# A change to a kernel

A Trainium2 kernel in Tile for eight cores. Each change is traced through the code before it is run; then its result is given, and at the end why.

## The inputs

From the reference program:

~~~python
D_MODEL = 1024
BATCH = 1
SEQ = 256
DEPTH = 2
CHUNK = 64
Q_BLOCK = 128
HEAD_DIM = 64
FOX_HEADS = 8
FOX_DIM = FOX_HEADS * HEAD_DIM
GLA_HEADS = 4
GLA_DK = 64
GLA_DV = 128
GLA_QK = GLA_HEADS * GLA_DK
GLA_V = GLA_HEADS * GLA_DV
GLA_RANK = 16
GLA_TAU = 16.0
MIX_WIDTH = FOX_DIM + GLA_V
IN_COLS = 3 * FOX_DIM + FOX_HEADS + 2 * GLA_QK + 2 * GLA_V + GLA_RANK
S5_GROUP = 16
S5_GROUPS = D_MODEL // S5_GROUP
S5_STATE = 64
D_FF = 2816
N_EXPERTS = 8
TOP_K = 2
EXPERT_FF = 2816
N_EVEN = (DEPTH + 1) // 2
N_ODD = DEPTH // 2
EPS = 1e-6
kernel_name = "fox_gla_s5_moe_adaln_hybrid"
~~~

The reference program's inputs, by name, type and shape, before any split over the cores:

~~~text
x: bfloat16 [1, 256, 1024]
c: bfloat16 [1, 1024]
e_norm_mix: bfloat16 [1, 1024]
e_mod_mix_w: bfloat16 [1, 1024, 3072]
e_mod_mix_b: bfloat16 [1, 3072]
e_w_in: bfloat16 [1, 1024, 3096]
e_fox_fb: bfloat16 [1, 8]
e_gla_w2: bfloat16 [1, 16, 256]
e_gla_b2: bfloat16 [1, 256]
e_gla_norm: bfloat16 [1, 128]
e_w_o: bfloat16 [1, 1024, 1024]
e_norm_ffn: bfloat16 [1, 1024]
e_mod_ffn_w: bfloat16 [1, 1024, 3072]
e_mod_ffn_b: bfloat16 [1, 3072]
e_ffn_gate: bfloat16 [1, 1024, 2816]
e_ffn_up: bfloat16 [1, 1024, 2816]
e_ffn_down: bfloat16 [1, 2816, 1024]
o_norm_mix: bfloat16 [1, 1024]
o_mod_mix_w: bfloat16 [1, 1024, 3072]
o_mod_mix_b: bfloat16 [1, 3072]
o_w_in: bfloat16 [1, 1024, 1024]
o_lam_re: bfloat16 [1, 64, 64]
o_lam_im: bfloat16 [1, 64, 64]
o_log_dt: bfloat16 [1, 64]
o_b_re: bfloat16 [1, 64, 64, 16]
o_b_im: bfloat16 [1, 64, 64, 16]
o_c_re: bfloat16 [1, 64, 16, 64]
o_c_im: bfloat16 [1, 64, 16, 64]
o_d_skip: bfloat16 [1, 1024]
o_w_glu: bfloat16 [1, 1024, 1024]
o_w_o: bfloat16 [1, 1024, 1024]
o_norm_ffn: bfloat16 [1, 1024]
o_mod_ffn_w: bfloat16 [1, 1024, 3072]
o_mod_ffn_b: bfloat16 [1, 3072]
o_router: bfloat16 [1, 1024, 8]
o_exp_gate: bfloat16 [1, 8, 1024, 2816]
o_exp_up: bfloat16 [1, 8, 1024, 2816]
o_exp_down: bfloat16 [1, 8, 2816, 1024]
final_norm: bfloat16 [1024]
~~~

## The kernel

This version passes the check below. Parts that the changes do not touch are left out, as marked.

~~~python
import math
import numpy as np
import concourse.bass as bass
from concourse import mybir
ALL = ("core_a", "core_b", "hbm")
GROUPS = [list(range(8))]
EPS = 1e-6
L = 8
NCH = 32
def input_shard_spec():
    col = (None, ALL)
    return {
        "e_norm_mix": col, "e_norm_ffn": col, "o_norm_mix": col, "o_norm_ffn": col,
        "o_d_skip": col, "final_norm": (ALL,),
        "e_w_o": (None, None, ALL), "o_w_in": (None, None, ALL),
        "o_w_glu": (None, None, ALL), "o_w_o": (None, None, ALL),
        "e_ffn_gate": (None, None, ALL), "e_ffn_up": (None, None, ALL),
        "e_ffn_down": (None, ALL, None),
        "e_fox_fb": col,
        "o_lam_re": (None, ALL, None), "o_lam_im": (None, ALL, None), "o_log_dt": col,
        "o_b_re": (None, ALL, None, None), "o_b_im": (None, ALL, None, None),
        "o_c_re": (None, ALL, None, None), "o_c_im": (None, ALL, None, None),
# ... lines 23 to 26 left out
def kernel(tc, ins, outs):
    nc = tc.nc
    dt = mybir.dt
    f32, f16, bf16, i32 = dt.float32, dt.float16, dt.bfloat16, dt.int32
    A = mybir.ActivationFunctionType
    O = mybir.AluOpType
    X = mybir.AxisListType
    V, S, G, T, SP = nc.vector, nc.scalar, nc.gpsimd, nc.tensor, nc.sync
    uid = [0]
    def nm(p="t"):
        uid[0] += 1
        return f"{p}{uid[0]}"
    pid = SP.partition_id()
    import contextlib
    with contextlib.ExitStack() as stack:
# ... lines 42 to 44 left out
        rxp = stack.enter_context(tc.sbuf_pool(name="rx", bufs=2))
# ... lines 46 to 48 left out
        def open_pool(name, side="left", bufs=1):
            st = contextlib.ExitStack()
            pools[name] = (st, st.enter_context(tc.sbuf_pool(name=name, bufs=bufs, side=side, reuse_waits="tile")))
            return pools[name][1]
        def close_pool(name):
            pools[name][0].close()
        phase = [None]
        def C(shape, d=f32, n="c"):
            x = nm(n)
            return cp.tile(shape, d, name=x, tag=x)
        def W(shape, d=f32, tag=None):
            x = nm("w")
            return phase[0].tile(shape, d, name=x, tag=tag or x)
        def PS(tag, d=f32, cols=512):
            return psp.tile([128, cols], d, name=nm("ps"), tag=tag)
        def mm(out, lhsT, rhs, start, stop):
            return T.matmul(out, lhsT=lhsT, rhs=rhs, start=start, stop=stop, skip_group_check=True)
        def table(name):
            S.preload_act_table_set(name)
        act = S.activation
        def raw(t):
            return t[:].bitcast(dt.uint16) if t.dtype == f16 else t[:]
        def broadcast(pairs):
            with tc.collective(replica_groups=GROUPS, shared_outs=[d[:] for d, _ in pairs], sems=len(pairs)) as cc:
                ns = [cc.remote_dma_broadcast_einops(raw(d), raw(s_), remote_sem=cc.sems[i],
                                                     repeat="R p f -> S p R f")
                      for i, (d, s_) in enumerate(pairs)]
                for i, (d, _) in enumerate(pairs):
                    cc.wait_inc(cc.sems[i], ns[i], acquire=[d[:]])
        WL = 264
        def exchange(mh, ml):
            hh = rxp.tile([128, 8, mh.shape[1]], f16, name=nm("hh"), tag="rxh")
            hl = rxp.tile([128, 8, ml.shape[1]], f16, name=nm("hl"), tag="rxl")
            broadcast([(hh, mh), (hl, ml)])
            return hh, hl
        def alltoall(src, dst):
            with tc.collective(replica_groups=GROUPS, shared_outs=[dst[:]], sems=1) as cc:
                n = cc.remote_dma_broadcast_einops(dst[:], src[:], remote_sem=cc.sems[0],
                                                   rearrange="R P S F -> S P R F")
                cc.wait_inc(cc.sems[0], n, acquire=[dst[:]])
# ... lines 89 to 92 left out
        def P(pool, shape, d=f32):
            x = nm("p")
            return pool.tile(shape, d, name=x, tag=x)
        def Q5(shape, d=f32, tag=None):
            x = nm("q")
            return (pools["ffn"][1] if "ffn" in pools else ffnw).tile(shape, d, name=x, tag=tag or x)
        def S5(shape, d=f32, tag=None):
            x = nm("s")
            return s5p.tile(shape, d, name=x, tag=tag or x)
        table("natural_log_exp_and_others")
        win = ins["e_w_in"][0]
        def load_mod_w(name):
            w = mwp.tile([128, 8, 3, 128], bf16, name=nm("mw"), tag="mw")
            b = C([128, 3], bf16)
            h = (w, b, name)
            for s in range(2):
                load_mod_slice(h, s)
            SP.dma_start(out=b[:], in_=ins[name + "_b"][0].rearrange("(s n) -> n s", s=3)[bass.ds(pid * 128, 128), :])
            return h
        def load_mod_slice(h, s):
            w, _, name = h
            SP.dma_start(out=w[:, :, s, :], in_=ins[name + "_w"][0, :, bass.ds(pid * 128 + s * 1024, 128)]
                         .rearrange("(k p) n -> p k n", p=128))
        def vec(name):
            v = C([128, 1], bf16)
            ap = ins[name][:] if name == "final_norm" else ins[name][0]
            SP.dma_start(out=v[:], in_=ap.unsqueeze(1))
            return v
        def load_win(dst, off, n):
            SP.dma_start(out=dst, in_=win[:, bass.ds(off, n)].rearrange("(k p) n -> p k n", p=128))
        def load_sq(dst, name):
            SP.dma_start(out=dst[:], in_=ins[name][0].rearrange("(k p) n -> p k n", p=128))
        def hold(dst, after):
            V.tensor_copy(out=dst, in_=after)
# ... lines 127 to 160 left out
        BA = Q5([128, 2, L, 4, 32], f16)
        CA = S5([128, 2, 4, L + 1, 32], f16)
        BB = Q5([128, 2, 4, 32], f16)
        KT = S5([128, L, 128], f16)
# ... lines 165 to 171 left out
        onesb = C([128, 128], bf16)
        V.memset(onesb[:], 1.0)
        c32 = W([128, 8])
        V.tensor_copy(out=c32[:], in_=ccol[:])
        ce = W([128, 8])
        V.tensor_scalar(out=ce[:], in0=c32[:], scalar1=-80.0, scalar2=None, op0=O.max)
# ... lines 178 to 183 left out
        V.tensor_copy(out=sc16[:, :, 0], in_=sc32[:])
        V.tensor_tensor(out=sc16[:, :, 1], in0=sc32[:], in1=sc16[:, :, 0], op=O.subtract)
        def mods_mm(h):
            w, b, _ = h
            p = PS("m")
            for s in range(2):
                for k in range(8):
                    mm(p[:, 2 * s:2 * s + 2], w[:, k, s, :], sc16[:, k, :], k == 0, k == 7)
            return p
        def mods_fin(h, p, normw):
            _, b, _ = h
            b1 = C([128, 1])
            V.tensor_scalar(out=b1[:], in0=b[:, 1:2], scalar1=1.0, scalar2=None, op0=O.add)
            t = C([128, 2])
            V.tensor_reduce(out=t[:], in_=p[:, 0:4].rearrange("p (s h) -> p s h", h=2), axis=X.X, op=O.add)
            a = C([128, 1])
            V.scalar_tensor_tensor(out=a[:], in0=t[:, 1:2], scalar=b1[:], in1=normw[:], op0=O.add, op1=O.mult)
            m = C([128, 1])
            V.tensor_tensor(out=m[:], in0=t[:, 0:1], in1=b[:, 0:1], op=O.add)
            return m, a
        def gate_mm(h):
            w, b, _ = h
            p = PS("m")
            for k in range(8):
                mm(p[:, 0:2], w[:, k, 2, :], sc16[:, k, :], k == 0, k == 7)
            return p
        def gate_fin(h, p):
            m = C([128, 1])
            V.tensor_reduce(out=m[:], in_=p[:, 0:2], axis=X.X, op=O.add)
            V.tensor_tensor(out=m[:], in0=m[:], in1=h[1][:, 2:3], op=O.add)
            return m
        def hilo2(mh, ml, src, scale=None):
            if scale is None:
                S.copy(out=mh[:], in_=src)
                V.tensor_tensor(out=ml[:, 0:256], in0=src, in1=mh[:], op=O.subtract)
            else:
                act(out=mh[:], in_=src, func=A.Copy, scale=scale)
                V.scalar_tensor_tensor(out=ml[:, 0:256], in0=src, scalar=scale, in1=mh[:], op0=O.mult,
                                       op1=O.subtract)
        def rstd_of(out, ss, n):
            act(out=out, in_=ss, func=A.Ln, scale=1.0 / n, bias=epsc[64:128, :])
            act(out=out, in_=out, func=A.Exp, scale=-0.5)
        def rstd_small(out, ss, n):
            V.tensor_scalar(out=out, in0=ss, scalar1=1.0 / n, scalar2=EPS, op0=O.mult, op1=O.add)
            G.tensor_tensor(out=out, in0=out, in1=nhalf[:], op=O.pow)
        wz = C([128, 512], bf16)
        V.memset(wz[:], 0.0)
        def warm(n, tag="m"):
            p = PS(tag) if n else None
            for _ in range(n):
                mm(p[:], wz[:, 0:128], wz[:], True, True)
# ... lines 235 to 238 left out
        V.scalar_tensor_tensor(out=sq2[:], in0=xfull[:, 1, :], scalar=1.0, in1=xfull[:, 1, :],
                               op0=O.mult, op1=O.mult, accum_out=ssx[:, 1:2])
# ... lines 241 to 244 left out
        V.tensor_copy(out=identb[:], in_=ident[:])
# ... lines 246 to 258 left out
        V.tensor_scalar(out=h32[:], in0=pt[:, 0:256], scalar1=a_mix[:], scalar2=m_mix[:], op0=O.mult, op1=O.add)
        V.tensor_tensor(out=ml1[:], in0=h32[:], in1=mh1[:], op=O.subtract)
# ... lines 261 to 267 left out
        iota = C([128, 128])
        G.iota(iota[:], pattern=[[1, 128]], base=0, channel_multiplier=0,
               allow_small_or_imprecise_dtypes=True)
        trib = C([128, 128], bf16)
# ... lines 272 to 275 left out
        def load_two(dst, src):
            for two in range(2):
                SP.dma_start(out=dst[two * 64:two * 64 + 64], in_=src[two])
# ... lines 279 to 308 left out
        V.tensor_copy(out=xT[:], in_=ptx[:, 0:256])
        identh = C([128, 128], f16)
        V.tensor_copy(out=identh[:], in_=ident[:])
# ... lines 312 to 317 left out
        BAT = S5([128, 2 * L, 128], f16)
        def shift_cols(ml, m):
            V.tensor_copy(out=ml[:, 256:257], in_=m[:, 0:1])
            V.tensor_tensor(out=ml[:, 257:258], in0=m[:, 0:1], in1=ml[:, 256:257], op=O.subtract)
        def proj(p, wt, rows, h, n=256):
            for i in range(2):
                for k in range(8):
                    mm(p[0:rows, 0:n], wt[:, k, 0:rows], h[i][:, k, 0:n], i == 0 and k == 0, i == 1 and k == 7)
# ... lines 326 to 328 left out
        S.copy(out=glr[:, 0, :], in_=pC[0:16, 0:256])
        V.tensor_tensor(out=glr[:, 1, :], in0=pC[0:16, 0:256], in1=glr[:, 0, :], op=O.subtract)
# ... lines 331 to 341 left out
        V.tensor_scalar(out=gc[g6, :], in0=pC[g6, 0:256], scalar1=-80.0, scalar2=None, op0=O.max)
        act(out=lat[g6, :], in_=pL[g6, 0:256], func=A.Abs, bias=b2[g6, :])
        act(out=lat[g6, :], in_=lat[g6, :], func=A.Exp, scale=-1.0)
        V.tensor_scalar(out=la[g6, :], in0=pL[g6, 0:256], scalar1=b2[g6, :], scalar2=0.0, op0=O.add, op1=O.min)
# ... lines 346 to 348 left out
        V.tensor_tensor(out=la[g6, :], in0=la[g6, :], in1=lat[g6, :], op=O.subtract)
        act(out=lt[f1, :], in_=pC[f1, 0:256], func=A.Abs, bias=fb[f1, :])
        V.tensor_tensor_scan(out=bcum[g6, :], data0=onesr[g6, :], data1=la[g6, :], initial=0.0,
                             op0=O.mult, op1=O.add)
        act(out=lt[f1, :], in_=lt[f1, :], func=A.Exp, scale=-1.0)
        act(out=lt[f1, :], in_=lt[f1, :], func=A.Ln, bias=1.0)
        NK = 4 * (L + 1)
        NB = 4 * NCH
# ... lines 357 to 366 left out
        TWO_PI_HI, TWO_PI_LO, MAGIC = 6.28125, 2 * math.pi - 6.28125, 12582912.0
        def reduce_angle(t, n):
            qf_ = Q5([128, n])
            G.tensor_scalar(out=qf_[:], in0=t, scalar1=1.0 / (2 * math.pi), scalar2=MAGIC, op0=O.mult, op1=O.add)
            G.tensor_scalar(out=qf_[:], in0=qf_[:], scalar1=-MAGIC, scalar2=None, op0=O.add)
            qh = Q5([128, n])
            for c in (-TWO_PI_HI, -TWO_PI_LO):
                G.tensor_scalar(out=qh[:], in0=qf_[:], scalar1=c, scalar2=None, op0=O.mult)
                G.tensor_add(t, t, qh[:])
            G.tensor_scalar(out=t, in0=t, scalar1=3.1415925, scalar2=-3.1415925, op0=O.min, op1=O.max)
# ... lines 377 to 396 left out
        V.tensor_scalar(out=nref[g6, 0:3], in0=bcum[g6, 63:192:64], scalar1=-T16, scalar2=None, op0=O.mult)
        V.tensor_scalar(out=pref[g6, 0:3], in0=bcum[g6, 63:192:64], scalar1=T16, scalar2=None, op0=O.mult)
        V.tensor_scalar(out=lf[f1, :], in0=pC[f1, 0:256], scalar1=fb[f1, :], scalar2=0.0, op0=O.add, op1=O.min)
# ... lines 400 to 407 left out
        BIG = 1e26
        kf = W([64, 256], f16)
        V.tensor_tensor(out=lf[f1, :], in0=lf[f1, :], in1=lt[f1, :], op=O.subtract)
# ... lines 411 to 414 left out
        V.tensor_tensor(out=qg[g6, 256:384], in0=eq[g6, 256:384], in1=pA[g6, 128:256], op=O.mult)
        V.tensor_tensor(out=kg[g6, 256:384], in0=ek[g6, 256:384], in1=pB[g6, 0:128], op=O.mult)
        act(out=qf[:], in_=pA[0:64, 0:256], func=A.Copy, scale=0.125)
        S.copy(out=kf[:], in_=pB[0:64, 0:256])
        V.tensor_tensor_scan(out=cum[f1, :], data0=onesr[f1, :], data1=lf[f1, :], initial=0.0,
                             op0=O.mult, op1=O.subtract)
        chi, clo = W([128, 256], f16), W([128, 256], f16)
        V.tensor_scalar(out=chi[f1, :], in0=cum[f1, :], scalar1=0.0625, scalar2=None, op0=O.mult)
        V.scalar_tensor_tensor(out=clo[f1, :], in0=cum[f1, :], scalar=0.0625, in1=chi[f1, :], op0=O.mult,
                               op1=O.subtract)
# ... lines 425 to 461 left out
        V.tensor_tensor(out=aT[:, 0:256], in0=pG[:, 0:256], in1=mc[:], op=O.mult)
        V.tensor_tensor(out=aT[:, 256:384], in0=pG[:, 256:384], in1=mc[:, 0:128], op=O.mult)
# ... lines 464 to 473 left out
        V.tensor_tensor(out=sg[g6, :], in0=eg[g6, :], in1=gc[g6, :], op=O.mult)
# ... lines 475 to 492 left out
        V.tensor_copy(out=pTs[:], in_=pT[:, 0:384])
        mix = W([128, 256])
        V.scalar_tensor_tensor(out=mix[g6, :], in0=pO[g6, 0:256], scalar=gn[g6, :], in1=sg[g6, :],
                               op0=O.mult, op1=O.mult)
        pF = PS("g")
        mm(pF[0:64, 0:256], vf[:, 0, :], pTs[:, 0:256], True, False)
        mm(pF[0:64, 128:256], vf[:, 1, :], pTs[:, 256:384], False, True)
        V.tensor_tensor(out=mix[g6, :], in0=mix[g6, :], in1=rg[g6, :], op=O.mult)
        m_ffn, a_ffn = mods_fin(mw_ffn, pmf, nw_ffn)
        V.memset(ml2[:, 258:WL], 0.0)
        shift_cols(ml2, m_ffn)
        S.copy(out=mh2[g6, :], in_=mix[g6, :])
        S.copy(out=mh2[0:64, :], in_=pF[0:64, 0:256])
        V.tensor_tensor(out=ml2[g6, 0:256], in0=mix[g6, :], in1=mh2[g6, :], op=O.subtract)
        V.tensor_tensor(out=ml2[0:64, 0:256], in0=pF[0:64, 0:256], in1=mh2[0:64, :], op=O.subtract)
        warm(2, "u")
        pgmix, pms5 = gate_mm(mw_mix), mods_mm(mw_s5)
# ... lines 510 to 532 left out
        V.tensor_scalar(out=trig[:, 1, :], in0=shalf[:], scalar1=-2.0, scalar2=1.0, op0=O.mult, op1=O.add)
# ... lines 534 to 538 left out
        def tables():
            for h in range(2):
                V.tensor_copy(out=cc2[:, h, :], in_=trig[:, 1, NK:])
            V.tensor_copy(out=ss2[:, 0, :], in_=trig[:, 0, NK:])
            V.tensor_scalar(out=ss2[:, 1, :], in0=trig[:, 0, NK:], scalar1=-1.0, scalar2=None, op0=O.mult)
            V.tensor_copy(out=rho[:], in_=mag[:, :, L:L + 1].to_broadcast([128, 4, NCH]))
            V.memset(rho[:, :, 0:1], 0.0)
        def norm_message(a, shm, early=False):
            mh, ml = C([128, 260 if early else 256], f16), C([128, WL], f16)
            sqt = C([128, 256], bf16)
            act(out=mh[:, 0:256], in_=xT[:], func=A.Copy, scale=a[:])
            V.tensor_tensor(out=sqt[:], in0=xT[:], in1=xT[:], op=O.mult)
            pss = PS("m")
            for i in range(2):
                mm(pss[:, i:i + 1], sqt[:, i * 128:(i + 1) * 128], onesb[:, 0:1], True, True)
            V.memset(ml[:, 256:WL], 0.0)
            if shm is not None:
                shift_cols(ml, shm)
            V.tensor_copy(out=mh[:, 256:260].bitcast(f32) if early else ml[:, 260:264].bitcast(f32), in_=pss[:, 0:2])
            V.scalar_tensor_tensor(out=ml[:, 0:256], in0=xT[:], scalar=a[:], in1=mh[:, 0:256], op0=O.mult,
                                   op1=O.subtract)
            return mh, ml
        def rstd_bcast(rx, early=False):
            ss = C([128, 2])
            V.tensor_reduce(out=ss[:], in_=(rx[0][:, :, 256:260] if early else rx[1][:, :, 260:264]).bitcast(f32).rearrange("p r i -> p i r"),
                            axis=X.X, op=O.add)
            r = C([128, 2])
            rstd_small(r[:], ss[:], 1024.0)
            dg = C([128, 2, 128])
            V.tensor_tensor(out=dg[:], in0=ident[:].unsqueeze(1).to_broadcast([128, 2, 128]),
                            in1=r[:].unsqueeze(2).to_broadcast([128, 2, 128]), op=O.mult)
            return dg
        def rstd_mm(dg):
            p = PS("m")
            mm(p[:, 0:256], ones[:], dg[:].rearrange("p i t -> p (i t)"), True, True)
            rb = C([128, 256])
            S.copy(out=rb[:], in_=p[:, 0:256])
            return rb
        def slab(tag, wt, src):
            p = PS(tag)
            proj(p, wt, 128, src)
            return p
        py = slab("y", wo, h2)
        V.scalar_tensor_tensor(out=xT[:], in0=py[:, 0:256], scalar=g_mix[:], in1=xT[:], op0=O.mult, op1=O.add)
# ... lines 583 to 585 left out
        def bias_mm(p, off, wt):
            for f in range(3):
                for k in range(8):
                    mm(p[:, off + 2 * f:off + 2 * f + 2], wt[:, k, f * 128:(f + 1) * 128], h2[1][:, k, 256:258],
                       k == 0, k == 7)
# ... lines 591 to 600 left out
        slot = [0]
        def expert_load(n, after):
            for i in range(n):
# ... lines 604 to 606 left out
                slot[0] += 1
                pool = wgp if n_ < 11 else pools["expu" if n_ < 22 else "expd" if n_ < 31 else "expd2"][1]
                shape = [128, 2, 1024] if which == "d" else [128, 8, 256]
                t = pool.tile(shape, bf16, name=f"W{which}{q}", tag=f"W{which}{q}")
                lst.append(t)
                if i == 0:
                    hold(t[0:1, 0, 0:1], after)
                src = es[which][:, 2 * q:2 * q + 2, :] if which == "d" else es[which][:, :, q * 256:(q + 1) * 256]
                SP.dma_start(out=t[:], in_=src)
        wi5, wgl, wo5 = S5([128, 8, 128], bf16), S5([128, 8, 128], bf16), S5([128, 8, 128], bf16)
# ... lines 617 to 635 left out
        eh = C([128, 8])
        SP.dma_start(out=eh[:], in_=eh8[bass.ds(pid, 1), :].to_broadcast([128, 8]))
        expert_load(2, ml3[0:1, 0:1])
        def cmul_parts(ar, ai, cr_, ci_, shape):
            t = [Q5(shape) for i in range(4)]
            return t, [lambda e: e.tensor_mul(t[0][:], ar, cr_), lambda e: e.tensor_mul(t[1][:], ai, ci_),
                       lambda e: e.tensor_mul(t[2][:], ar, ci_), lambda e: e.tensor_mul(t[3][:], ai, cr_)]
        sh = [128, 4, L + 1, 16]
        tCA, mCA = cmul_parts(pre_[:].unsqueeze(3).to_broadcast(sh), pim_[:].unsqueeze(3).to_broadcast(sh),
                              cT[:, 0].unsqueeze(2).to_broadcast(sh), cT[:, 1].unsqueeze(2).to_broadcast(sh), sh)
        for o in mCA:
            o(G)
        t1, t2, nr = Q5([128, 4]), Q5([128, 4]), Q5([128, 4])
        fre, fim = Q5([128, 4]), Q5([128, 4])
        V.tensor_scalar(out=nr[:], in0=pre_[:, :, 1], scalar1=-1.0, scalar2=None, op0=O.add)
# ... lines 651 to 660 left out
        sh = [128, 4, 16]
        tb, ops = cmul_parts(fre[:].unsqueeze(2).to_broadcast(sh), fim[:].unsqueeze(2).to_broadcast(sh), br[:], bi[:],
                             sh)
        for o in ops:
# ... lines 665 to 671 left out
        bias = W([128, 6])
        V.tensor_reduce(out=bias[:, 0:3], in_=pbias[:, 0:6].rearrange("p (j h) -> p j h", h=2), axis=X.X, op=O.add)
        fact = W([128, 3, 2, 256], f16)
        def proj_f(wt, p, f, h):
            for k in range(8):
                mm(p[:, 0:256], wt[:, k, f * 128:(f + 1) * 128], h3[h][:, k, 0:256], k == 0 and h == 0,
                   k == 7 and h == 1)
        def gate_up(f):
            pg, pu = PS("g"), PS("u")
            for p, wt in ((pg, wg), (pu, wu)):
                for h in range(2):
                    proj_f(wt, p, f, h)
            return pg, pu
        def glu_out(f, pg, pu, rb):
            gt, ut = W([128, 256], tag=f"gt{f % 2}"), W([128, 256], tag=f"ut{f % 2}")
            V.tensor_tensor(out=gt[:], in0=pg[:, 0:256], in1=rb[:], op=O.mult)
            act(out=gt[:], in_=gt[:], func=A.Silu, bias=bias[:, f:f + 1])
            V.tensor_tensor(out=ut[:], in0=pu[:, 0:256], in1=rb[:], op=O.mult)
            V.scalar_tensor_tensor(out=ut[:], in0=ut[:], scalar=bias[:, 3 + f:4 + f], in1=gt[:], op0=O.add,
                                   op1=O.mult)
            S.copy(out=fact[:, f, 0, :], in_=ut[:])
            V.tensor_tensor(out=fact[:, f, 1, :], in0=ut[:], in1=fact[:, f, 0, :], op=O.subtract)
        def down(f, t0=0, t1=256):
            r = 96 if f == 2 else 128
            for j in range(8):
                o = (j % 2) * 256
                for h in range(2):
                    mm(yps[j // 2][:, o + t0:o + t1], wd[0:r, f, j * 128:(j + 1) * 128], fact[0:r, f, h, t0:t1],
                       f == 0 and h == 0 and j % 2 == 0, f == 2 and h == 1)
        dg3 = rstd_bcast(h3)
        pgu0, pgu1 = (PS("g"), PS("u")), (PS("g"), PS("u"))
# ... lines 703 to 707 left out
        for f, p in ((0, pgu0[1]), (1, pgu1[1])):
            for h in range(2):
                proj_f(wu, p, f, h)
            if f == 0:
                bias_mm(p, 256, wu)
        V.tensor_reduce(out=bias[:, 3:6], in_=pgu0[1][:, 256:262].rearrange("p (j h) -> p j h", h=2), axis=X.X,
                        op=O.add)
        glu_out(0, *pgu0, rb)
        sh = [128, L, 4, 16]
        lp = [t[:, :, 0:L].rearrange("p g l -> p l g").unsqueeze(3).to_broadcast(sh) for t in (pre_, pim_)]
        tBA, mBA = cmul_parts(lp[0], lp[1], bbr[:].unsqueeze(1).to_broadcast(sh), bbi[:].unsqueeze(1).to_broadcast(sh),
                              sh)
        for o in mBA:
            o(G)
        for sl, ks in halves:
            V.tensor_sub(CA[sl, 0, :, :, ks], tCA[0][sl], tCA[1][sl])
            V.scalar_tensor_tensor(out=CA[sl, 1, :, :, ks], in0=tCA[2][sl], scalar=-1.0, in1=tCA[3][sl],
                                   op0=O.mult, op1=O.subtract)
        glu_out(1, *pgu1, rb)
        pgu2 = gate_up(2)
# ... lines 728 to 735 left out
        for hf in range(2):
# ... lines 737 to 739 left out
            for q in range(4):
                (S.copy if q % 2 else V.tensor_copy)(out=part[:, 2 * q:2 * q + 2, :], in_=yps[q][:]
                                                     .rearrange("p (j t) -> p j t", j=2)[:, :, ts])
            parts.append(part)
            prxs.append(prx)
        with tc.collective(replica_groups=GROUPS, shared_outs=[p[:] for p in prxs], sems=2) as cc:
            ns = [cc.remote_dma_broadcast_einops(prxs[i][:], parts[i][:], remote_sem=cc.sems[i],
                                                 rearrange="R P S F -> S P R F") for i in range(2)]
# ... lines 748 to 753 left out
        ysum = W([128, 256])
        V.tensor_reduce(out=ysum[:, 0:128], in_=prxs[0][:].rearrange("p r t -> p t r"), axis=X.X, op=O.add)
        g_ffn = gate_fin(mw_ffn, pgf)
        g_s5 = gate_fin(mw_s5, pgs)
# ... lines 758 to 767 left out
        for half in range(2):
            for l in range(L):
                T.transpose(pb[half][:, l * 128:(l + 1) * 128], BA[:, half, l, :, :].rearrange("p g c -> p (g c)"),
                            identh[:])
        warm(8, "u")
        V.tensor_reduce(out=ysum[:, 128:256], in_=prxs[1][:].rearrange("p r t -> p t r"), axis=X.X, op=O.add)
        V.scalar_tensor_tensor(out=xT[:], in0=ysum[:], scalar=g_ffn[:], in1=xT[:], op0=O.mult, op1=O.add)
        mh5, ml5 = norm_message(a_s5, None, True)
# ... lines 776 to 783 left out
        V.tensor_copy(out=BAT[:, 0:L, :].rearrange("p l s -> p (l s)"), in_=pb[0][:])
        S.copy(out=BAT[:, L:2 * L, :].rearrange("p l s -> p (l s)"), in_=pb[1][:])
        close_pool("ffn")
        close_pool("ffnw")
# ... lines 788 to 792 left out
        bias5 = W([128, 1])
        V.tensor_reduce(out=bias5[:], in_=pb5[:, 0:2], axis=X.X, op=O.add)
        dsk3 = W([128, 1])
        V.tensor_copy(out=dsk3[:], in_=dsk[:])
        dg5 = rstd_bcast(h5, True)
        pu5, prb = PS("g"), PS("m")
        for i in range(2):
            for k in range(8):
                mm(pu5[:, 0:256], wi5[:, k, :], h5[i][:, k, 0:256], i == 0 and k == 0, i == 1 and k == 7)
                if i == 1 and k == 2:
                    mm(prb[:, 0:256], ones[:], dg5[:].rearrange("p i t -> p (i t)"), True, True)
        rb5 = W([128, 256])
        S.copy(out=rb5[:], in_=prb[:, 0:256])
        warm(5, "y")
        u32 = W([128, 256])
        V.tensor_tensor(out=u32[:], in0=pu5[:, 0:256], in1=rb5[:], op=O.mult)
        expert_load(4, u32[0:1, 0:1])
        u16 = W([128, NCH, L], f16)
        for g in range(4):
            r = slice(g * 32, (g + 1) * 32)
            o = u16m[r, g, :, :].rearrange("p n j -> p (n j)")
            if g % 2:
                act(out=o, in_=u32[r, :], func=A.Identity, bias=bias5[r, :])
            else:
                V.tensor_scalar(out=o, in0=u32[r, :], scalar1=bias5[r, :], scalar2=None, op0=O.add)
        act(out=u16[:].rearrange("p n j -> p (n j)"), in_=u32[:], func=A.Identity, bias=bias5[:])
        du = W([128, 256])
        V.tensor_scalar(out=du[:], in0=u32[:], scalar1=bias5[:], scalar2=dsk3[:], op0=O.add, op1=O.mult)
# ... lines 821 to 827 left out
        for l in range(L):
            mm(yv[:, :, l:L], KT[:, l, :], u16[:, :, 0:L - l], l == 0, False)
        g_moe = gate_fin(mw_moe, p_moe[:, 4:6])
        m_moe, a_moe = mods_fin(mw_moe, p_moe, nw_moe)
# ... lines 832 to 834 left out
        V.tensor_tensor(out=t_c[:], in0=pv2, in1=cc2[:], op=O.mult)
        V.tensor_tensor(out=t_s[:, 0, :], in0=pv2[:, 1, :], in1=ss2[:, 0, :], op=O.mult)
        V.tensor_tensor(out=t_s[:, 1, :], in0=pv2[:, 0, :], in1=ss2[:, 1, :], op=O.mult)
        V.tensor_tensor(out=t_c[:], in0=t_c[:], in1=t_s[:], op=O.add)
# ... lines 839 to 842 left out
        V.tensor_tensor(out=t_s[:, 0, :], in0=wsc[:, 1, :], in1=ss2[:, 1, :], op=O.mult)
        V.tensor_tensor(out=t_s[:, 1, :], in0=wsc[:, 0, :], in1=ss2[:, 0, :], op=O.mult)
        V.tensor_tensor(out=t_c[:], in0=wsc[:], in1=cc2[:], op=O.mult)
        sst = W([128, 2, 4, NCH], f16)
        V.tensor_tensor(out=sst[:].rearrange("p r g n -> p r (g n)"), in0=t_c[:], in1=t_s[:], op=O.add)
        for g in range(4):
            for j in range(L):
                for ri in range(2):
                    mm(yv[g * 32:(g + 1) * 32, 1:NCH, j], CA[:, ri, g, j + 1, :], sst[:, ri, g, 0:NCH - 1],
                       False, ri == 1)
        y32 = W([128, 256])
        V.tensor_tensor(out=y32[:], in0=py5[:, 0:256], in1=du[:], op=O.add)
# ... lines 855 to 859 left out
        shift_cols(ml6, m_moe)
        V.tensor_tensor(out=ml6[:, 0:256], in0=yg[:], in1=mh6[:], op=O.subtract)
        warm(12)
        h6 = exchange(mh6, ml6)
        expert_load(1, ml6[0:1, 0:1])
        V.tensor_scalar(out=yg[:], in0=yg[:], scalar1=0.5, scalar2=None, op0=O.mult)
        r32 = C([128, 8])
        V.tensor_copy(out=r32[:], in_=routb[:])
        aR = C([128, 8])
        V.tensor_scalar(out=aR[:], in0=r32[:], scalar1=a_moe[:], scalar2=None, op0=O.mult)
        shb = C([128, 128])
        V.tensor_scalar(out=shb[:], in0=ones[:], scalar1=m_moe[:, 0:1], scalar2=None, op0=O.mult)
        fn32 = C([128, 1])
        V.tensor_copy(out=fn32[:], in_=fnw[:])
        pz = slab("g", wgl, h6)
        shk = C([128, 8])
        V.tensor_reduce(out=shk[:], in_=h6[1][:, :, 256:258], axis=X.X, op=O.add)
        expert_load(1, shk[0:1, 0:1])
        ze = W([128, 256])
        act(out=ze[:], in_=pz[:, 0:256], func=A.Tanh, scale=0.5)
        y2 = W([128, 256])
        V.scalar_tensor_tensor(out=y2[:], in0=ze[:], scalar=1.0, in1=yg[:], op0=O.add, op1=O.mult)
# ... lines 882 to 886 left out
        NP = 26
# ... lines 888 to 892 left out
        V.scalar_tensor_tensor(out=xT[:], in0=po[:, 0:256], scalar=g_s5[:], in1=xT[:], op0=O.mult, op1=O.add)
# ... lines 894 to 900 left out
        V.tensor_tensor(out=sq8[:], in0=xT[:], in1=xT[:], op=O.mult)
# ... lines 902 to 905 left out
        for i in range(2):
            T.transpose(p8t[:, i * 128:(i + 1) * 128], xa8[:, i * 128:(i + 1) * 128], identh[:])
        for i in range(2):
            mm(p8[:, i:i + 1], sq8[:, i * 128:(i + 1) * 128], onesb[:, 0:1], True, True)
        msg8 = W([128, MW8], f16)
        S.copy(out=msg8[:, 0:256], in_=p8t[:, 0:256])
        V.tensor_copy(out=msg8[:, 256:MW8].bitcast(f32), in_=p8[:, 0:NP])
        h8 = W([128, 8, MW8], f16)
        broadcast([(h8, msg8)])
        expert_load(len(plan), msg8[0:1, 0:1])
        gd = W([128, 2, 128])
        V.tensor_scalar(out=gd[:, 0, :], in0=ident[:], scalar1=g_moe[:], scalar2=None, op0=O.mult)
        V.tensor_scalar(out=gd[:, 1, :], in0=ident[:], scalar1=fn32[:], scalar2=None, op0=O.mult)
        pX = PS("m")
        for i in range(2):
            T.transpose(pX[:, i * 128:(i + 1) * 128], xT[:, i * 128:(i + 1) * 128], ident[:])
        mm(pX[:, 256:512], ones[:], gd[:].rearrange("p a d -> p (a d)"), True, True)
        xgf = W([128, 4, 128])
        S.copy(out=xgf[:].rearrange("p a d -> p (a d)"), in_=pX[:])
        fixed = [PS("g"), PS("u"), PS("g"), PS("u")]
        for t in fixed:
            V.memset(t[:], 0.0)
        table("silu_and_others")
        warm(13)
        pay = W([128, NP])
        V.tensor_reduce(out=pay[:], in_=h8[:, :, 256:MW8].bitcast(f32).rearrange("p r i -> p i r"), axis=X.X,
                        op=O.add)
        r8 = W([128, 2])
        rstd_small(r8[:], pay[:, 0:2], 1024.0)
        lg = W([128, 2, 8])
        top = W([128, 2, 8])
        lown = W([128, 2])
        junk = W([128, 2, 8])
        for i in range(2):
            V.scalar_tensor_tensor(out=lg[:, i, :], in0=pay[:, 2 + 8 * i:10 + 8 * i], scalar=r8[:, i:i + 1],
                                   in1=pay[:, 18:26], op0=O.mult, op1=O.add)
        for i in range(2):
            V.max(out=top[:, i, :], in_=lg[:, i, :])
        for i in range(2):
            V.scalar_tensor_tensor(out=junk[:, i, :], in0=lg[:, i, :], scalar=1.0, in1=eh[:], op0=O.mult,
                                   op1=O.mult, accum_out=lown[:, i:i + 1])
        sel, selb = W([128, 2]), W([128, 2], bf16)
        V.tensor_tensor(out=selb[:], in0=lown[:], in1=top[:, :, 1], op=O.is_ge)
        V.tensor_tensor(out=sel[:], in0=lown[:], in1=top[:, :, 1], op=O.is_ge)
        srs = W([128, 2])
        V.tensor_tensor(out=srs[:], in0=sel[:], in1=r8[:], op=O.mult)
        ppos = PS("m")
        mm(ppos[:, 0:2], trib[:], selb[:], True, False)
        mm(ppos[:, 1:2], onesb[:], selb[:, 0:1], False, True)
        mm(ppos[:, 4:5], onesb[:], selb[:, 0:1], True, False)
        mm(ppos[:, 4:5], onesb[:], selb[:, 1:2], False, True)
        pos = W([128, 2])
        V.tensor_copy(out=pos[:], in_=ppos[:, 0:2])
        NF = 22
        gate = W([128, 2])
        cnt = W([1, 2], i32)
        def gate_and_count():
            d12 = W([128, 2])
            V.tensor_tensor(out=d12[:], in0=top[:, :, 0], in1=top[:, :, 1], op=O.subtract)
            sg2 = W([128, 2])
            act(out=sg2[:], in_=d12[:], func=A.Tanh, scale=0.5)
            is1 = W([128, 2])
            V.tensor_tensor(out=is1[:], in0=lown[:], in1=top[:, :, 0], op=O.is_ge)
            V.tensor_scalar(out=is1[:], in0=is1[:], scalar1=2.0, scalar2=-1.0, op0=O.mult, op1=O.add)
            V.tensor_tensor(out=gate[:], in0=sg2[:], in1=is1[:], op=O.mult)
            V.tensor_scalar(out=gate[:], in0=gate[:], scalar1=0.5, scalar2=0.5, op0=O.mult, op1=O.add)
            V.tensor_tensor(out=gate[:], in0=gate[:], in1=sel[:], op=O.mult)
        part8 = W([128, 8, 256], f16)
        slots = T.shape_register(0)
        def expert_pass(ps_):
            pos_s = pos
            if ps_:
                pos_s = W([128, 2], tag="pos_s")
                V.tensor_scalar(out=pos_s[:], in0=pos[:], scalar1=-128.0 * ps_, scalar2=None, op0=O.add)
            if ps_ == 0:
                warm(3, "y")
            P1 = W([128, 2, 128], f16, tag="P1")
            P2 = W([128, 2, 128], f16, tag="P2")
            for i in range(2):
                V.tensor_scalar(out=P1[:, i, :], in0=iota[:], scalar1=pos_s[:, i:i + 1], scalar2=srs[:, i:i + 1],
                                op0=O.is_equal, op1=O.mult)
            if ps_ == 0:
                V.tensor_copy(out=cnt[:, 0:1], in_=ppos[0:1, 4:5])
                V.tensor_scalar(out=cnt[:, 1:2], in0=ppos[0:1, 4:5], scalar1=128.0, scalar2=1.0, op0=O.min, op1=O.max)
            hgs = [W([128, 4, 128], bf16, tag="hg%d" % kk) for kk in range(2)]
            phs = [PS("m"), PS("m")]
            for kk in range(2):
                for i in range(2):
                    for k4 in range(4):
                        mm(phs[kk][:, k4 * 128:(k4 + 1) * 128], h8[:, kk * 4 + k4, i * 128:(i + 1) * 128],
                           P1[:, i, :], i == 0 and k4 == 0, i == 1)
            for k4 in range(4):
                act(out=hgs[0][:, k4, :], in_=phs[0][:, k4 * 128:(k4 + 1) * 128], func=A.Identity,
                    bias=shk[:, k4:k4 + 1])
            V.tensor_tensor(out=hgs[1][:], in0=phs[1][:].rearrange("p (k c) -> p k c", k=4),
                            in1=shk[:, 4:8].unsqueeze(2).to_broadcast([128, 4, 128]), op=O.add)
            py0, py1 = PS("y"), PS("y")
            if ps_ == 0:
                n_pe = nc.values_load(cnt[:, 1:2], engines=[mybir.EngineType.PE], min_val=1, max_val=128)
                T.move_shape([slots], [[(1, n_pe)]])
            acts = {}
            def gate_up_pair(q):
                pgu = fixed[q % 4] if ps_ == 0 else PS("g" if q % 2 else "u")
                for h, wt in enumerate((Wg[q], Wu[q])):
                    for f in range(2):
                        for k in range(8):
                            po_, ri_ = pgu[:, h * 256 + f * 128:h * 256 + (f + 1) * 128], hgs[k // 4][:, k % 4, :]
                            if ps_ == 0:
                                po_, ri_ = po_.shape_from_register(slots), ri_.shape_from_register(slots)
                            mm(po_, wt[:, k, f * 128:(f + 1) * 128], ri_, k == 0, k == 7)
                ex = W([128, 256], tag=f"ex{q % 2}")
                act(out=ex[:], in_=pgu[:, 0:256], func=A.Silu)
                ac = W([128, 2, 128], f16, tag=f"ac{q % 3}")
                V.tensor_tensor(out=ac[:].rearrange("p f c -> p (f c)"), in0=ex[:], in1=pgu[:, 256:512], op=O.mult)
                acts[q] = ac
            def down_pair(q):
                for f in range(2):
                    for hh, py_ in ((0, py0), (1, py1)):
                        mm(py_[:], acts[q][:, f, :], Wd[q][:, f, hh * 512:(hh + 1) * 512], q == 0 and f == 0,
                           q == NF // 2 - 1 and f == 1)
            for q in range(NF // 2):
                gate_up_pair(q)
                if q == 0:
                    if ps_ == 0:
                        gate_and_count()
                    for i in range(2):
                        V.tensor_scalar(out=P2[:, i, :], in0=iota[:], scalar1=pos_s[:, i:i + 1], scalar2=gate[:, i:i + 1],
                                        op0=O.is_equal, op1=O.mult)
                if q:
                    down_pair(q - 1)
                if q == 3:
                    pp2 = PS("m", f16, 1024)
                    for i in range(2):
                        T.transpose(pp2[:, i * 128:(i + 1) * 128], P2[:, i, :], identh[:])
                    P2T = W([128, 256], f16, tag="P2T")
                    V.tensor_copy(out=P2T[:], in_=pp2[:, 0:256])
            down_pair(NF // 2 - 1)
            yb = W([128, 1024], f16, tag="yb")
            S.copy(out=yb[:, 0:512], in_=py0[:])
            V.tensor_copy(out=yb[:, 512:1024], in_=py1[:])
            for hh in range(2):
                for i in range(2):
                    p = PS("g" if i else "u")
                    mm(p[:], P2T[:, i * 128:(i + 1) * 128], yb[:, hh * 512:(hh + 1) * 512], True, True)
                    o = part8[:, hh * 4:(hh + 1) * 4, i * 128:(i + 1) * 128]
                    pv = p[:].rearrange("p (s d) -> p s d", s=4)
                    if ps_:
                        V.tensor_tensor(out=o, in0=pv, in1=o, op=O.add)
                    elif i and hh:
                        V.tensor_copy(out=o[:, 0:2], in_=pv[:, 0:2])
                        S.copy(out=o[:, 2:4], in_=pv[:, 2:4])
                    elif i:
                        V.tensor_copy(out=o, in_=pv)
                    else:
                        S.copy(out=o, in_=pv)
        expert_pass(0)
        n_own = nc.values_load(cnt[:, 0:1], min_val=0, max_val=256)
        with tc.If(n_own > 128):
            expert_pass(1)
        prx8 = W([128, 8, 256], f16)
        alltoall(part8, prx8)
        ysum8 = PS("m")
        for r in range(8):
            mm(ysum8[:, 0:256], identh[:], prx8[:, r, :], r == 0, r == 7)
        x9, xf = W([128, 2, 128], tag="xa"), W([128, 256], tag="sqt")
        V.tensor_tensor(out=x9[:], in0=ysum8[:, 0:256].rearrange("p (i d) -> p i d", i=2),
                        in1=xgf[:, 2:3, :].to_broadcast([128, 2, 128]), op=O.mult)
        V.tensor_tensor(out=x9[:], in0=x9[:], in1=xgf[:, 0:2, :], op=O.add)
        msg9 = W([128, 260], f16)
        for i in range(2):
            act(out=xf[:, i * 128:(i + 1) * 128], in_=x9[:, i, :], func=A.Square,
                accum_out=msg9[:, 256:260].bitcast(f32)[:, i:i + 1])
        V.tensor_tensor(out=msg9[:, 0:256].rearrange("p (i d) -> p i d", i=2), in0=x9[:],
                        in1=xgf[:, 3:4, :].to_broadcast([128, 2, 128]), op=O.mult)
        h9 = rxp.tile([128, 8, 260], f16, name="h9", tag="rxl")
        broadcast([(h9, msg9)])
        ss9 = W([128, 2])
        V.tensor_reduce(out=ss9[:], in_=h9[:, :, 256:260].bitcast(f32).rearrange("p r i -> p i r"), axis=X.X,
                        op=O.add)
        r9 = W([128, 2])
        rstd_small(r9[:], ss9[:], 1024.0)
        ob = W([128, 2, 8, 128], bf16)
        for i in range(2):
            hv = h9[:, :, i * 128:(i + 1) * 128]
            n = 4 if i else 8
            if i:
                act(out=ob[:, i, n:, :], in_=hv[:, n:, :], func=A.Copy, scale=r9[:, i:i + 1])
            V.tensor_scalar(out=ob[:, i, 0:n, :], in0=hv[:, 0:n, :], scalar1=r9[:, i:i + 1], scalar2=None, op0=O.mult)
            SP.dma_start(out=outs[0][0, i * 128:(i + 1) * 128, :], in_=ob[:, i, :, :].rearrange("p r d -> p (r d)"))
        close_pool("moe")
        close_pool("expd2")
        close_pool("expd")
        close_pool("expu")
~~~

## The check

Each version is built for the chip and then run in the instruction-level simulator with its race detector on. The run must end, and the outputs must be finite and agree with the reference within bounds. A version can fail by a data race, a semaphore race, a deadlock, NaN or inf, wrong values, a read of memory that it has not written, or a refusal by the build. The simulator fills memory that was never written with NaN and refuses most reads of bytes that still belong to an earlier tile. Tile gives a tile its slot at its first write; tiles of one tag take their slots in the order in which the code first writes them, while other ready work may be reordered; a deadlock over slots is found when the kernel is built. The race detector takes semaphore waits and drains, with what follows from them, as order. Queue order serves between TensorE's matmuls and transposes, except in the row-tile case below; on another engine it does not order a compute instruction's write after an earlier compute instruction's read, whatever the distance. It also counts as data races, when nothing orders them, two engines on one PSUM bank and 32-partition quadrant, reads included; two matmuls from different row tiles of one tiling mode into one bank and quadrant; and two Pool instructions in which different Q7 cores both read or both write the same 16 partitions, the cores being counted from each operand's start partition. A wait on an engine's compute instruction covers its earlier compute instructions. Most reads of SBUF or PSUM bytes last written under another tensor's name are refused, padding included.

## Change 1, to the kernel above

~~~diff
--- before.py
+++ after.py
@@ -957,21 +957,61 @@
         pos = W([128, 2])
         V.tensor_copy(out=pos[:], in_=ppos[:, 0:2])
         NF = 22
-        gate = W([128, 2])
-        cnt = W([1, 2], i32)
-        def gate_and_count():
-            d12 = W([128, 2])
-            V.tensor_tensor(out=d12[:], in0=top[:, :, 0], in1=top[:, :, 1], op=O.subtract)
-            sg2 = W([128, 2])
+        cnt = W([1, 3], i32)
+        part8 = W([128, 8, 2, 128], f16)
+        V.memset(part8[:, :, 1, :], 0.0)
+        slots = T.shape_register(0)
+        posa, gall = W([128, 2, 8]), W([128, 2, 8])
+        PT = W([128, 2, 8, 128], f16)
+        P2s = {}
+        def sel_all():
+            sela, selab = W([128, 2, 8]), W([128, 2, 8], bf16)
+            thr = top[:, :, 1:2].to_broadcast([128, 2, 8])
+            V.tensor_tensor(out=selab[:], in0=lg[:], in1=thr, op=O.is_ge)
+            V.tensor_tensor(out=sela[:], in0=lg[:], in1=thr, op=O.is_ge)
+            return sela, selab
+        def rank_all(selab):
+            ppa = PS("m")
+            sf = selab[:].rearrange("p i e -> p (i e)")
+            mm(ppa[:, 0:16], trib[:], sf, True, False)
+            mm(ppa[:, 8:16], onesb[:], selab[:, 0, :], False, True)
+            mm(ppa[:, 16:24], onesb[:], selab[:, 0, :], True, False)
+            mm(ppa[:, 16:24], onesb[:], selab[:, 1, :], False, True)
+            V.tensor_copy(out=posa[:].rearrange("p i e -> p (i e)"), in_=ppa[:, 0:16])
+            mx = W([1, 1])
+            V.tensor_reduce(out=mx[:], in_=ppa[0:1, 16:24], axis=X.X, op=O.max)
+            V.tensor_copy(out=cnt[:, 2:3], in_=mx[:])
+        def gate_all(sela):
+            d12, is1 = W([128, 2, 1]), W([128, 2, 8])
+            V.tensor_tensor(out=d12[:], in0=top[:, :, 0:1], in1=top[:, :, 1:2], op=O.subtract)
+            sg2 = W([128, 2, 1])
             act(out=sg2[:], in_=d12[:], func=A.Tanh, scale=0.5)
-            is1 = W([128, 2])
-            V.tensor_tensor(out=is1[:], in0=lown[:], in1=top[:, :, 0], op=O.is_ge)
-            V.tensor_scalar(out=is1[:], in0=is1[:], scalar1=2.0, scalar2=-1.0, op0=O.mult, op1=O.add)
-            V.tensor_tensor(out=gate[:], in0=sg2[:], in1=is1[:], op=O.mult)
-            V.tensor_scalar(out=gate[:], in0=gate[:], scalar1=0.5, scalar2=0.5, op0=O.mult, op1=O.add)
-            V.tensor_tensor(out=gate[:], in0=gate[:], in1=sel[:], op=O.mult)
-        part8 = W([128, 8, 256], f16)
-        slots = T.shape_register(0)
+            sg1, sgo = W([128, 2, 1]), W([128, 2, 1])
+            V.tensor_scalar(out=sgo[:], in0=sg2[:], scalar1=-0.5, scalar2=0.5, op0=O.mult, op1=O.add)
+            V.tensor_tensor(out=is1[:], in0=lg[:], in1=top[:, :, 0:1].to_broadcast([128, 2, 8]), op=O.is_ge)
+            V.tensor_tensor(out=is1[:], in0=is1[:], in1=sg2[:].to_broadcast([128, 2, 8]), op=O.mult)
+            V.tensor_tensor(out=is1[:], in0=is1[:], in1=sgo[:].to_broadcast([128, 2, 8]), op=O.add)
+            V.tensor_tensor(out=gall[:], in0=is1[:], in1=sela[:], op=O.mult)
+        def scatter_rows(e, pos_):
+            P2 = W([128, 2, 128], f16, tag="P2_%d" % e)
+            for i in range(2):
+                V.tensor_scalar(out=P2[:, i, :], in0=iota[:], scalar1=pos_[:, i, e:e + 1], scalar2=gall[:, i, e:e + 1],
+                                op0=O.is_equal, op1=O.mult)
+            P2s[e] = P2
+        def scatter_columns(tag):
+            pts = [PS(tag, f16, 1024) for i in range(2)]
+            for i in range(2):
+                for e in range(8):
+                    T.transpose(pts[i][:, e * 128:(e + 1) * 128], P2s[e][:, i, :], identh[:])
+            return pts
+        def scatter_evac(pts, PT_):
+            S.copy(out=PT_[:, 0].rearrange("p e t -> p (e t)"), in_=pts[0][:])
+            V.tensor_copy(out=PT_[:, 1].rearrange("p e t -> p (e t)"), in_=pts[1][:])
+        def combine(ps_, PT_):
+            for i in range(2):
+                for e in range(8):
+                    mm(ysum8[:, i * 128:(i + 1) * 128], PT_[:, i, e, :], prx8[:, e, ps_, :], False,
+                       ps_ == 0 and e == 7)
         def expert_pass(ps_):
             pos_s = pos
             if ps_:
@@ -980,7 +1020,6 @@
             if ps_ == 0:
                 warm(3, "y")
             P1 = W([128, 2, 128], f16, tag="P1")
-            P2 = W([128, 2, 128], f16, tag="P2")
             for i in range(2):
                 V.tensor_scalar(out=P1[:, i, :], in0=iota[:], scalar1=pos_s[:, i:i + 1], scalar2=srs[:, i:i + 1],
                                 op0=O.is_equal, op1=O.mult)
@@ -1025,53 +1064,44 @@
                            q == NF // 2 - 1 and f == 1)
             for q in range(NF // 2):
                 gate_up_pair(q)
-                if q == 0:
-                    if ps_ == 0:
-                        gate_and_count()
-                    for i in range(2):
-                        V.tensor_scalar(out=P2[:, i, :], in0=iota[:], scalar1=pos_s[:, i:i + 1], scalar2=gate[:, i:i + 1],
-                                        op0=O.is_equal, op1=O.mult)
+                if ps_ == 0:
+                    if q == 0:
+                        sela, selab = sel_all()
+                        gate_all(sela)
+                    elif q == 1:
+                        rank_all(selab)
+                    elif q < 10:
+                        scatter_rows(q - 2, posa)
                 if q:
                     down_pair(q - 1)
-                if q == 3:
-                    pp2 = PS("m", f16, 1024)
-                    for i in range(2):
-                        T.transpose(pp2[:, i * 128:(i + 1) * 128], P2[:, i, :], identh[:])
-                    P2T = W([128, 256], f16, tag="P2T")
-                    V.tensor_copy(out=P2T[:], in_=pp2[:, 0:256])
             down_pair(NF // 2 - 1)
-            yb = W([128, 1024], f16, tag="yb")
-            S.copy(out=yb[:, 0:512], in_=py0[:])
-            V.tensor_copy(out=yb[:, 512:1024], in_=py1[:])
-            for hh in range(2):
-                for i in range(2):
-                    p = PS("g" if i else "u")
-                    mm(p[:], P2T[:, i * 128:(i + 1) * 128], yb[:, hh * 512:(hh + 1) * 512], True, True)
-                    o = part8[:, hh * 4:(hh + 1) * 4, i * 128:(i + 1) * 128]
-                    pv = p[:].rearrange("p (s d) -> p s d", s=4)
-                    if ps_:
-                        V.tensor_tensor(out=o, in0=pv, in1=o, op=O.add)
-                    elif i and hh:
-                        V.tensor_copy(out=o[:, 0:2], in_=pv[:, 0:2])
-                        S.copy(out=o[:, 2:4], in_=pv[:, 2:4])
-                    elif i:
-                        V.tensor_copy(out=o, in_=pv)
-                    else:
-                        S.copy(out=o, in_=pv)
+            pts = scatter_columns("m") if ps_ == 0 else None
+            S.copy(out=part8[:, 0:4, ps_, :], in_=py0[:].rearrange("p (s d) -> p s d", s=4))
+            V.tensor_copy(out=part8[:, 4:8, ps_, :], in_=py1[:].rearrange("p (s d) -> p s d", s=4))
+            if ps_ == 0:
+                scatter_evac(pts, PT)
         expert_pass(0)
         n_own = nc.values_load(cnt[:, 0:1], min_val=0, max_val=256)
         with tc.If(n_own > 128):
             expert_pass(1)
-        prx8 = W([128, 8, 256], f16)
-        alltoall(part8, prx8)
-        ysum8 = PS("m")
-        for r in range(8):
-            mm(ysum8[:, 0:256], identh[:], prx8[:, r, :], r == 0, r == 7)
+        prx8 = rxp.tile([128, 8, 2, 128], f16, name="prx8", tag="rxh")
+        alltoall(part8[:].rearrange("p r a d -> p r (a d)"), prx8[:].rearrange("p r a d -> p r (a d)"))
+        ysum8 = PS("g")
+        mm(ysum8[:, 0:256], wz[:, 0:128], wz[:, 0:256], True, False)
+        n_max = nc.values_load(cnt[:, 2:3], min_val=0, max_val=256)
+        with tc.If(n_max > 128):
+            pos1, PT1 = W([128, 2, 8]), rxp.tile([128, 2, 8, 128], f16, name="PT1", tag="rxh")
+            V.tensor_scalar(out=pos1[:], in0=posa[:], scalar1=-128.0, scalar2=None, op0=O.add)
+            for e in range(8):
+                scatter_rows(e, pos1)
+            scatter_evac(scatter_columns("u"), PT1)
+            combine(1, PT1)
+        combine(0, PT)
         x9, xf = W([128, 2, 128], tag="xa"), W([128, 256], tag="sqt")
-        V.tensor_tensor(out=x9[:], in0=ysum8[:, 0:256].rearrange("p (i d) -> p i d", i=2),
-                        in1=xgf[:, 2:3, :].to_broadcast([128, 2, 128]), op=O.mult)
-        V.tensor_tensor(out=x9[:], in0=x9[:], in1=xgf[:, 0:2, :], op=O.add)
         msg9 = W([128, 260], f16)
+        for i in range(2):
+            V.tensor_tensor(out=x9[:, i], in0=ysum8[:, i * 128:(i + 1) * 128], in1=xgf[:, 2, :], op=O.mult)
+            V.tensor_tensor(out=x9[:, i], in0=x9[:, i], in1=xgf[:, i, :], op=O.add)
         for i in range(2):
             act(out=xf[:, i * 128:(i + 1) * 128], in_=x9[:, i, :], func=A.Square,
                 accum_out=msg9[:, 256:260].bitcast(f32)[:, i:i + 1])
~~~

### Trace

1. The hunks in order.
- Hunk 1: `cnt` becomes [1,3]. `part8` becomes [128,8,2,128] f16 with `part8[:, :, 1, :]` memset to zero. New tiles are `posa`, `gall` and `PT` in the phase pool. `sel_all`, `rank_all`, `gate_all`, `scatter_rows`, `scatter_columns`, `scatter_evac` and `combine` replace `gate_and_count`.
- Hunk 2: the local `P2` allocation goes.
- Hunk 3: the new helpers run at q = 0, 1 and 2..9. `P2T`, `yb` and the per-core scatter matmuls go; py0/py1 are copied straight into `part8`. `prx8` moves to `rxp`, tag "rxh". `ysum8` moves to PSUM tag "g" and is seeded by a zero matmul. `tc.If(n_max > 128)` makes `pos1` and `PT1`. `x9` is computed per i.

2. Does every helper see its data? At q=0 `sel_all` gives `sela, selab`. At q=1 `rank_all(selab)` uses the same local. At q=2..9, `scatter_rows(q - 2, posa)` covers e = 0..7, and q=10 does nothing. `gall` is fully written at q=0, `posa` at q=1. With ps_=1 all of this is skipped and `pts` is None. `P2s[0..7]` are complete before `scatter_columns("m")`. `sg1` is allocated but never written or read, so it holds no bytes anyone needs.

3. Rank arithmetic. `sf` has column i*8+e. `mm(ppa[:, 0:16], trib...)` has start True; `ppa[:, 8:16]` then adds the i=0 totals with start False, where the bits are set. The third matmul starts a group at 16:24 in the same bank and clears the bank's bits, but columns 0:16 are already final and keep their data. The fourth adds at 16:24, whose bits the third set. This is the per-expert form of `ppos`, and per the Trainium skill's PSUM page `first_mm` clears bits, not data. Column 16+e holds expert e's count on every partition, so the max in partition 0 is right and goes to `cnt[:, 2:3]`.

4. Gate arithmetic. `sgo` is 0.5 - 0.5t. For the top expert, 1·t + 0.5 - 0.5t = 0.5 + 0.5t; for the second, 0.5 - 0.5t. Both equal the old formula, and multiplying by `sela` zeroes the rest. Broadcasts [128,2,1] to [128,2,8] are step-0 reads on VectorE, all in SBUF.

5. Is `cnt` safe in parts? Columns 0 and 1 are written in pass 0 before `n_pe` is loaded; column 2 is written at q=1, before the `n_max` load. The column-2 write touches other bytes than the `n_pe` load, and Tile tracks accesses. All three columns are written before they are read.

6. Transposes: `PS(tag, f16, 1024)` is 2048 bytes, one bank. Eight f16 transposes of 128 columns fill 0..1023 with aligned even runs, so each element lands in place. Each clears bits, but nothing accumulates there. Result: `pts[i][slot, e*128+t] = P2_e[t, i, slot]`. `scatter_evac` uses ScalarE on pts[0] and VectorE on pts[1], different tiles and so different banks. `PT[:, i, e, :]` is therefore [slot, token], the right stationary operand.

7. Could "m" slots lock up? The count of `psp` buffers is in left-out lines, but `fixed` already needs two "g" and two "u" tiles together. ppa's first write needs an earlier "m" tile released: the phs tiles are read into `hgs` before q=0. pts then takes two after ppa's two reads (`posa`, `mx`). pass 1's phs follow `scatter_evac`, which is issued before the If. py0/py1 are evacuated by the two copies before pass 1 takes "y". `ysum8` on "g" comes after the last fixed/g readers. `scatter_columns("u")` needs two "u" tiles, as `fixed` did. No cycle.

8. Old slot rows: does `part8` ever carry unwritten bytes? Half 0 is fully written: py0 fills slabs 0..3, py1 slabs 4..7, each [128,4,128]. Half 1 is zero by memset or overwritten by pass 1; the writes hit the same bytes and Tile orders them. Rows beyond `n_pe` come from `fixed` columns memset to zero, silu(0)*0 = 0. In pass 1, rows past the count hold finite values from `shk`, which zero rows of `PT1` cancel.

9. Exchange. `alltoall` slices the rearranged [128,8,256] views again with `[:]`; the merged (a d) run is contiguous. Core s receives slab s from each r at `prx8[:, r]`, so `prx8[:, e, ps_, :]` is expert e's slots for this core's columns. Every byte of the 4096 per partition is written and acquired before the reads.

10. Slot reuse on "rxh", a shared receive target. bufs=2; h6's f16 tile was last read by `slab("g", wgl, h6)`, and an exchange in lines 882 to 892 would only shift the parity. `prx8` takes one slot and `PT1`, the next tile of the tag, takes the other, whose readers are finished too. Could a peer write while the old tile is still being read? `tc.collective` with `shared_outs` is the mechanism every `exchange` on this rotating tag uses, and Tile supplies the release wait on that slot. It closes there. `h9` is on "rxl", apart.

11. Combination. `mm(ysum8[:, 0:256], wz..., True, False)` clears the bank's bits, writes zeros and sets bits for 256 columns. All later matmuls have start False and add. e=0: PT[:, i, 0, :] times prx8[:, 0, 0, :]; middle e=4; last e=7 with stop, which has no effect on the bits. When `n_max > 128`, `combine(1, PT1)` adds first. TensorE writes land in issue order. The If's `scatter_columns("u")` clears bits only in other banks. Without the If, half 1 is unused and correctly so, since no rank reaches 128. If another core's expert overflows, `n_max` is the same on all cores, because each reduces the same broadcast payload.

12. Ranks at the boundary: pass 0 matches `iota` 0..127 with `posa`; rank 128 matches nothing, while `pos1` gives 0 in the second half. `P2_e` tags are rewritten inside the If; their earlier readers are the pass 0 transposes, and Tile's release covers them.

13. `x9`: `ysum8[:, i*128...]` (PSUM) times `xgf[:, 2, :]` (SBUF) has one PSUM input. VectorE reads after every matmul traced to that bank; Tile's bank dependency orders the two engines. `msg9` is allocated before use, `x9` is fully written per i, and the Square pass follows.

14. Space. In the phase pool `prx8` (4096), `P2` (512), `P2T` (512) and `yb` (2048) leave: 7168. `PT` (4096) and eight `P2_e` (4096) come: 8192. Small tiles add several hundred bytes. Growth is near 1.5 KiB; the total cannot be formed. On "rxh" 4096 bytes do not exceed the 256-column f16 messages already there.

15. Forecast weighing. No fault was followed to a failure. The riskiest access is the remote write into `prx8` on the reused "rxh" slot, closed by `shared_outs=[dst[:]]` with `acquire=[dst[:]]` and the two-slot alternation against `PT1`. Remaining doubt sits with the small growth in space and the second If. A pass is expected.

Verdict before the run: it passes the check (chance of passing: 80 in 100).

### Result

The version passed the check.

## Why change 1 passed

A near version deadlocked:

~~~text
concourse.bass_interp.DeadlockException: Deadlock detected!
Tile ps378_2294 (needed by I-2286, BassTileConditionalBlock from kernel.py::1084) is waiting for a slot of tag 'm' of pool 'ps' (bufs=2); all of that tag's slots are held by ps372_2252, ps373_2253.
If the tiles on a line above must be live at the same time, raise bufs= for their tag or give some of them another tag.
Core 0, ins I-2773, InstRemoteDMABroadcastHostgenTriggerAnt from kernel.py::85 deadlocked waiting for instruction I-2286, BassTileConditionalBlock from kernel.py::1084 to start in instruction I-2773
[cut]
~~~

From that version to this one:

~~~diff
--- before.py
+++ after.py
@@ -1079,6 +1079,7 @@
             S.copy(out=part8[:, 0:4, ps_, :], in_=py0[:].rearrange("p (s d) -> p s d", s=4))
             V.tensor_copy(out=part8[:, 4:8, ps_, :], in_=py1[:].rearrange("p (s d) -> p s d", s=4))
-            return pts
-        pts = expert_pass(0)
+            if ps_ == 0:
+                scatter_evac(pts, PT)
+        expert_pass(0)
         n_own = nc.values_load(cnt[:, 0:1], min_val=0, max_val=256)
         with tc.If(n_own > 128):
@@ -1086,5 +1087,4 @@
         prx8 = rxp.tile([128, 8, 2, 128], f16, name="prx8", tag="rxh")
         alltoall(part8[:].rearrange("p r a d -> p r (a d)"), prx8[:].rearrange("p r a d -> p r (a d)"))
-        scatter_evac(pts, PT)
         ysum8 = PS("g")
         mm(ysum8[:, 0:256], wz[:, 0:128], wz[:, 0:256], True, False)
~~~

The place most easily broken is tag "m", which has two slots (`bufs=2` in the message). `pts = scatter_columns("m") if ps_ == 0 else None` takes both. They come free only when `scatter_evac` has read them. Pass 1, inside `with tc.If(n_own > 128):`, needs "m" again for `phs = [PS("m"), PS("m")]`.

In this version `if ps_ == 0:` / `scatter_evac(pts, PT)` ends pass 0, so both readers precede the If and nothing they need comes later.

The near version returned `pts` and called `scatter_evac(pts, PT)` after `alltoall`. Its message says ps378_2294, needed by the conditional block I-2286, waits for tag 'm', whose slots ps372_2252 and ps373_2253 hold. The serial numbers of `nm` identify them: 372 and 373 are the two tiles of `pts`, pass 1 then names `pos_s`, `P1` and the two `hgs` (374 to 377), so ps378 is its first `phs` tile. Tile schedules an If as one unit, and tiles of a tag get slots in code order. The block needed slots that only readers behind it could free, and the broadcast I-2773, which the `tc.collective` line of `alltoall` makes, waited for the block.

The deciding rule, from the message and Tile's slot order, is that a tile's last reader must be able to run before the block that needs its slot. Tile found the near version's cycle while building, so that version gives no program for a chip.

The trace in hindsight. The forecast was right. Step 7 decided it: "pass 1's phs follow `scatter_evac`, which is issued before the If" is the line the near version breaks. Its two-slot inference agrees with the message's bufs=2.

Step 14 is incomplete rather than wrong: "`prx8` (4096), `P2` (512), `P2T` (512) and `yb` (2048) leave: 7168". `W([128, 8, 256], f16)` is 4096 bytes, so the sum is right, but `gate`, `d12`, `sg2` and `is1` leave too. Those four are 32 bytes before padding and the new small tiles come to about 390, so "several hundred bytes" holds and the growth is about 1.4 KiB, close to the 1.5 listed.

Step 10 could not see every reader of "rxh", since some lines that may use it are left out. The build settles the space and slot doubts; the run settles the receive-order doubt for the simulator only.

To carry over. When PSUM tiles are filled before a Tile conditional whose body takes the same tag, check that their last readers are able to run before the conditional, counting the tag's slots.
